# A change to a kernel

A Trainium2 kernel in raw Bass for eight cores. Each change is traced through the code before it is run; then its result is given, and at the end why.

## The reference

~~~python
import math
import jax, jax.numpy as jnp
from jax import lax
import numpy as np
D_MODEL = 1024
BATCH = 4
SEQ = 4096
DEPTH = 1
MEM_LEN = 256
HEAD_DIM = 64
N_Q_HEADS = 8
N_KV_HEADS = 2
GROUP = N_Q_HEADS // N_KV_HEADS
WINDOW = 128
BLOCK = 128
ATTN_W = N_Q_HEADS * HEAD_DIM
KV_W = N_KV_HEADS * HEAD_DIM
CONV_W = D_MODEL // 2
CONV_K = 31
N_CROSS_HEADS = 4
CROSS_HEAD_DIM = 128
CROSS_W = N_CROSS_HEADS * CROSS_HEAD_DIM
N_BRANCH = 3
RMS_EPS = 1e-6
LN_EPS = 1e-5
NEG_BIG = -1e30
SPLIT_SIZES = [ATTN_W, KV_W, KV_W, ATTN_W, 2 * CONV_W, CONV_W, CROSS_W, CROSS_W, N_BRANCH * D_MODEL]
IN_W = sum(SPLIT_SIZES)
SPLIT_POINTS = [int(v) for v in np.cumsum(SPLIT_SIZES)[:-1]]
ALIBI_SLOPES = np.array([2.0 ** (-8.0 * (i + 1) / N_Q_HEADS) for i in range(N_Q_HEADS)], dtype=np.float32)
kernel_name = "hybrid_swa_conformer_conv_memxattn_gated"
def rmsnorm(x, g):
    xf = x.astype(jnp.float32)
    y = xf * lax.rsqrt(jnp.mean(xf * xf, axis=-1, keepdims=True) + RMS_EPS)
    return (y * g.astype(jnp.float32)).astype(x.dtype)
def layernorm(x, g, b):
    xf = x.astype(jnp.float32)
    mu = jnp.mean(xf, axis=-1, keepdims=True)
    var = jnp.mean(jnp.square(xf - mu), axis=-1, keepdims=True)
    y = (xf - mu) * lax.rsqrt(var + LN_EPS)
    return (y * g.astype(jnp.float32) + b.astype(jnp.float32)).astype(x.dtype)
def _band(t, nb):
    B = t.shape[0]
    pad = jnp.zeros((B, BLOCK) + t.shape[2:], t.dtype)
    tp = jnp.concatenate([pad, t], axis=1).reshape((B, nb + 1, BLOCK) + t.shape[2:])
    return jnp.concatenate([tp[:, :-1], tp[:, 1:]], axis=2)
def sliding_window_attention(q, k, v, pos, sinks):
    B, S = q.shape[0], q.shape[1]
    nb = S // BLOCK
    qb = q.reshape(B, nb, BLOCK, N_KV_HEADS, GROUP, HEAD_DIM)
    kw = _band(k, nb)
    vw = _band(v, nb)
    pad_pos = jnp.broadcast_to(pos[:, :1] - (WINDOW + 1), (B, BLOCK))
    pos_p = jnp.concatenate([pad_pos, pos], axis=1).reshape(B, nb + 1, BLOCK)
    kpos = jnp.concatenate([pos_p[:, :-1], pos_p[:, 1:]], axis=2)
    qpos = pos.reshape(B, nb, BLOCK)
    delta = qpos[:, :, :, None] - kpos[:, :, None, :]
    allowed = (delta >= 0) & (delta < WINDOW)
    scale = 1.0 / math.sqrt(HEAD_DIM)
    s = jnp.einsum('bnqhgd,bnkhd->bnhgqk', qb, kw).astype(jnp.float32) * scale
    slopes = jnp.asarray(ALIBI_SLOPES).reshape(N_KV_HEADS, GROUP)
    s = s - slopes[None, None, :, :, None, None] * delta[:, :, None, None, :, :].astype(jnp.float32)
    s = jnp.where(allowed[:, :, None, None, :, :], s, NEG_BIG)
    sink = jnp.broadcast_to(sinks.astype(jnp.float32).reshape(N_KV_HEADS, GROUP)[None, None, :, :, None, None],
                            s.shape[:-1] + (1,))
    p = jax.nn.softmax(jnp.concatenate([s, sink], axis=-1), axis=-1)[..., :-1]
    o = jnp.einsum('bnhgqk,bnkhd->bnqhgd', p.astype(v.dtype), vw)
    return o.reshape(B, S, ATTN_W)
def conformer_conv(u, b_glu, w_dw, b_dw, ln_g, ln_b):
    u = u + b_glu
    a = u[..., :CONV_W] * jax.nn.sigmoid(u[..., CONV_W:])
    c = lax.conv_general_dilated(a, w_dw, window_strides=(1,), padding=[(CONV_K - 1, 0)],
                                 dimension_numbers=('NWC', 'WIO', 'NWC'),
                                 feature_group_count=CONV_W) + b_dw
    return jax.nn.silu(layernorm(c, ln_g, ln_b))
def memory_cross_attention(qc, mem_n, w_mem_kv):
    B, S = qc.shape[0], qc.shape[1]
    kv = mem_n @ w_mem_kv
    km = kv[..., :CROSS_W].reshape(B, MEM_LEN, N_CROSS_HEADS, CROSS_HEAD_DIM)
    vm = kv[..., CROSS_W:].reshape(B, MEM_LEN, N_CROSS_HEADS, CROSS_HEAD_DIM)
    q = qc.reshape(B, S, N_CROSS_HEADS, CROSS_HEAD_DIM)
    s = jnp.einsum('bshd,bmhd->bhsm', q, km).astype(jnp.float32) / math.sqrt(CROSS_HEAD_DIM)
    p = jax.nn.softmax(s, axis=-1)
    o = jnp.einsum('bhsm,bmhd->bshd', p.astype(vm.dtype), vm)
    return o.reshape(B, S, CROSS_W)
def setup_inputs(seed: int = 0) -> dict:
    key = jax.random.key(seed)
    ks = jax.random.split(key, 20)
    nrm = lambda k, shape, fan_in: jax.random.normal(k, shape, jnp.float32) * (fan_in ** -0.5)
    x = jax.random.normal(ks[0], (BATCH, SEQ, D_MODEL), jnp.float32)
    mem = jax.random.normal(ks[1], (BATCH, MEM_LEN, D_MODEL), jnp.float32)
    offset = jax.random.randint(ks[2], (BATCH, 1), 0, 1024, dtype=jnp.int32)
    positions = offset + jnp.arange(SEQ, dtype=jnp.int32)[None, :]
    return {
        "x": x,
        "mem": mem,
        "positions": positions,
        "norm_g": 1.0 + 0.02 * jax.random.normal(ks[3], (DEPTH, D_MODEL), jnp.float32),
        "w_in": nrm(ks[4], (DEPTH, D_MODEL, IN_W), D_MODEL),
        "attn_sinks": 0.5 * jax.random.normal(ks[5], (DEPTH, N_Q_HEADS), jnp.float32),
        "w_o_attn": nrm(ks[6], (DEPTH, ATTN_W, D_MODEL), ATTN_W),
        "b_glu": 0.02 * jax.random.normal(ks[7], (DEPTH, 2 * CONV_W), jnp.float32),
        "w_dw": nrm(ks[8], (DEPTH, CONV_K, 1, CONV_W), CONV_K),
        "b_dw": 0.02 * jax.random.normal(ks[9], (DEPTH, CONV_W), jnp.float32),
        "ln_g": 1.0 + 0.02 * jax.random.normal(ks[10], (DEPTH, CONV_W), jnp.float32),
        "ln_b": 0.02 * jax.random.normal(ks[11], (DEPTH, CONV_W), jnp.float32),
        "w_pw": nrm(ks[12], (DEPTH, CONV_W, D_MODEL), CONV_W),
        "b_pw": 0.02 * jax.random.normal(ks[13], (DEPTH, D_MODEL), jnp.float32),
        "mem_norm_g": 1.0 + 0.02 * jax.random.normal(ks[14], (DEPTH, D_MODEL), jnp.float32),
        "w_mem_kv": nrm(ks[15], (DEPTH, D_MODEL, 2 * CROSS_W), D_MODEL),
        "w_o_cross": nrm(ks[16], (DEPTH, CROSS_W, D_MODEL), CROSS_W),
        "w_out": nrm(ks[17], (DEPTH, D_MODEL, D_MODEL), D_MODEL),
        "final_norm_g": 1.0 + 0.02 * jax.random.normal(ks[18], (D_MODEL,), jnp.float32),
    }
def reference(x, mem, positions, norm_g, w_in, attn_sinks, w_o_attn, b_glu, w_dw, b_dw,
              ln_g, ln_b, w_pw, b_pw, mem_norm_g, w_mem_kv, w_o_cross, w_out, final_norm_g):
    B, S = x.shape[0], x.shape[1]
    for l in range(DEPTH):
        h = rmsnorm(x, norm_g[l])
        proj = h @ w_in[l]
        (q, k, v, g_attn, u_conv, g_conv, q_cross, g_cross, merge) = jnp.split(proj, SPLIT_POINTS, axis=-1)
        a = sliding_window_attention(q.reshape(B, S, N_Q_HEADS, HEAD_DIM),
                                     k.reshape(B, S, N_KV_HEADS, HEAD_DIM),
                                     v.reshape(B, S, N_KV_HEADS, HEAD_DIM),
                                     positions, attn_sinks[l])
        y_attn = (a * jax.nn.silu(g_attn)) @ w_o_attn[l]
        c = conformer_conv(u_conv, b_glu[l], w_dw[l], b_dw[l], ln_g[l], ln_b[l])
        y_conv = (c * jax.nn.silu(g_conv)) @ w_pw[l] + b_pw[l]
        mem_n = rmsnorm(mem, mem_norm_g[l])
        m = memory_cross_attention(q_cross, mem_n, w_mem_kv[l])
        y_cross = (m * jax.nn.silu(g_cross)) @ w_o_cross[l]
        gates = jax.nn.sigmoid(merge).reshape(B, S, N_BRANCH, D_MODEL)
        merged = gates[:, :, 0] * y_attn + gates[:, :, 1] * y_conv + gates[:, :, 2] * y_cross
        x = x + merged @ w_out[l]
    return rmsnorm(x, final_norm_g)
~~~

## The kernel

This version passes the check below. Parts that the changes do not touch are left out, as marked.

~~~python
import contextlib
import math
import numpy as np
import concourse.bass as bass
import concourse.mybir as mybir
from concourse.bass_utils import run_bass_kernel_spmd
DT = mybir.dt
ALU = mybir.AluOpType
AF = mybir.ActivationFunctionType
F32 = DT.float32
BF = DT.bfloat16
I32 = DT.int32
ESZ = {DT.float32: 4, DT.bfloat16: 2, DT.int32: 4}
D_MODEL = 1024
# ... lines 15 to 17 left out
NTOK = 2048
HALO = 128
NT = NTOK + HALO
KC = 8
CONV_K = 31
CH = CONV_K - 1
RMS_EPS = 1e-6
# ... lines 25 to 27 left out
TG = 512
NTG = NTOK // TG
C_GX = 0
C_GM = 8
# ... lines 32 to 37 left out
C_HV = C_SINK + 4
C_WR = C_HV + 4
NCONST = C_WR + 128
# ... lines 41 to 55 left out
class _Op:
    __slots__ = ("idx", "eng", "emit", "deps", "signal", "sigval", "sem", "inc")
    def __init__(self, idx, eng, emit):
        self.idx = idx
        self.eng = eng
# ... lines 61 to 66 left out
class Prog:
# ... lines 68 to 88 left out
        for lo, hi in _ap_runs(ap):
# ... lines 90 to 93 left out
    def add(self, eng, emit, reads=(), writes=(), dsem=None, final=False):
        idx = len(self.ops)
        op = _Op(idx, eng, emit)
        if dsem is not None:
# ... lines 98 to 128 left out
        for d in deps:
            p = self.ops[d]
            if p.sem is not None:
# ... lines 132 to 141 left out
        if final:
            self.final_waits.append(idx)
        return idx
    def emit_all(self):
        nc = self.nc
        counts = {}
        for op in self.ops:
            if op.signal:
                s = op.sem if op.sem is not None else op.eng
# ... lines 151 to 153 left out
        with contextlib.ExitStack() as st:
            sems = {n: st.enter_context(nc.semaphore("s_" + n)) for n in sem_names}
# ... lines 156 to 158 left out
            def run(engname, e):
                seen = {}
                for op in ops:
# ... lines 162 to 164 left out
                    for d in op.deps:
                        p = ops[d]
                        s = p.sem if p.sem is not None else p.eng
# ... lines 168 to 175 left out
                    if op.signal:
                        s = op.sem if op.sem is not None else op.eng
# ... lines 178 to 186 left out
            def _(e):
                run("pe", e)
            @block.scalar
            def _(e):
                run("act", e)
            @block.vector
            def _(e):
                run("dve", e)
            @block.gpsimd
            def _(e):
                run("pool", e)
            @block.sync
            def _(e):
                run("sp", e)
class Arena:
    def __init__(self, nc, nbytes):
        self.t = nc.alloc_sbuf_tensor("arena", [128, nbytes // 4], F32)
        self.nbytes = nbytes
        self.cur = 0
        self.limit = nbytes
    def view(self, off, shape, dtype):
        es = ESZ[dtype]
        n = 1
        for s in shape:
            n *= s
        nb = n * es
        assert off % 4 == 0 and nb % 4 == 0, (off, nb)
        assert off + nb <= self.nbytes, (off, nb, self.nbytes)
        ap = self.t[:, off // 4:(off + nb) // 4]
        if dtype != F32:
            ap = ap.bitcast(dtype)
        if len(shape) == 2:
            ap = ap.rearrange("p (a b) -> p a b", a=shape[0])
        elif len(shape) == 3:
            ap = ap.rearrange("p (a b c) -> p a b c", a=shape[0], b=shape[1])
        return ap
    def alloc(self, shape, dtype):
        es = ESZ[dtype]
        n = 1
        for s in shape:
            n *= s
        nb = (n * es + 63) // 64 * 64
        off = self.cur
        assert off + nb <= self.limit, ("arena overflow", off, nb, self.limit)
        self.cur += nb
        return self.view(off, shape, dtype)
def build_program():
    nc = bass.Bass("TRN2", target_bir_lowering=False)
    def din(name, shape, dtype=F32):
        return nc.dram_tensor(name, list(shape), dtype, kind="ExternalInput").ap()
    xT_d = din("xT", [KC, 128, NT])
    xtok_d = din("xtok", [NTOK, D_MODEL])
    memT_d = din("memT", [KC, 128, 256])
    consts_d = din("consts", [128, NCONST])
# ... lines 241 to 247 stand in the diff
    out_d = nc.dram_tensor("out", [NTOK, D_MODEL], F32, kind="ExternalOutput").ap()
    A = Arena(nc, ARENA)
    psum = nc.alloc_psum_tensor("psum", [128, 4096], F32)
    def bank(b, lo=0, hi=512):
        return psum[:, b * 512 + lo:b * 512 + hi]
    P = Prog(nc)
    hTh = A.alloc([KC, HALO], BF)
    hT_off = A.cur
    hT = [A.alloc([KC, TG], BF) for _ in range(NTG)]
    gA_off = A.cur
# ... lines 258 to 262 left out
    consts = A.alloc([NCONST], F32)
    fg = A.alloc([D_MODEL], F32)
    ident = A.alloc([128], BF)
    ones_bf = A.alloc([128], BF)
    onesm_bf = A.alloc([128], BF)
    ones_f = A.alloc([128], F32)
    esink = A.alloc([4], F32)
    E32 = A.alloc([32], BF)
    hb2 = A.alloc([4], F32)
    kmT = A.alloc([4, 256], BF)
    vm = A.alloc([2, 512], BF)
    nhvB = A.alloc([2], F32)
    epsT = A.alloc([2], F32)
    mhalf = A.alloc([4], F32)
# ... lines 277 to 282 stand in the diff
        return A.view(R0 + off, shape, dtype)
    mw = [view(s * SLAB, [KC, 512], BF) for s in range(5)]
    tm = [None, view(40960, [TG], F32), view(43008, [TG], F32)]
    merged_a = view(46592, [KC, TG], BF)
    sg = [view(54784 + s * 2048, [TG], F32) for s in range(3)]
    tm[0] = view(54784 + 6144, [TG], F32)
    mw.append(view(62976, [KC, 512], BF))
    wout = [view(62976 + SLAB + s * SLAB, [KC, 512], BF) for s in range(2)]
    junk = view(87552, [D_MODEL], BF)
    wo3 = [view(89600 + s * SLAB, [4, 1024], BF) for s in range(3)]
# ... lines 293 to 299 stand in the diff
    XS = 75264
    CP = 32
    RW = 544
    Rt = view(0, [4, 4, RW], BF)
    ytmp = [view(17408 + s * 2048, [TG], F32) for s in range(2)]
    stmp = [view(21504 + s * 1024, [TG], BF) for s in range(2)]
    cfp = view(23552, [4, TG], F32)
    cbf = view(31744, [4, TG], BF)
    csq = view(35840, [4, TG], BF)
    m2 = view(39936, [TG], F32)
    var = view(41984, [TG], F32)
    rsl = view(44032, [TG], F32)
    w_ul = view(XS, [KC, 512], BF)
    w_ug = view(XS + SLAB, [KC, 512], BF)
    w_gc = view(XS + 2 * SLAB, [KC, 512], BF)
    aT = view(XS + 3 * SLAB, [4, CP + NTOK], BF)
    wmem_sb = A.view(gC_off, [KC, 1024], BF)
    sig = [A.view(gC_off + 12288 + s * 2048, [TG], F32) for s in range(2)]
    Lw = A.view(gX_off, [128, 32], BF)
    memT = A.view(gX_off + 8192, [KC, 256], F32)
    sgc = [A.view(gX_off + 8192 + s * 4096, [4, TG], BF) for s in range(2)]
    def region(lo, hi):
        A.cur = lo
        A.limit = hi
    def ccol(c, n=1):
        return consts[:, c:c + n]
    def mm(out, lhsT, rhs, start, stop, tile_position=None):
        if tile_position is None:
            P.add("pe", lambda e: e.matmul(out, lhsT=lhsT, rhs=rhs, start=start, stop=stop),
                  reads=[lhsT, rhs], writes=[out])
        else:
            P.add("pe", lambda e: e.matmul(out, lhsT=lhsT, rhs=rhs, start=start, stop=stop, tile_position=tile_position),
                  reads=[lhsT, rhs], writes=[out])
    def act(out, in_, func, bias=None, scale=None, accum_out=None, extra_reads=()):
# ... lines 334 to 348 left out
    def tt(eng, out, in0, in1, op):
        P.add(eng, lambda e: e.tensor_tensor(out=out, in0=in0, in1=in1, op=op), reads=[in0, in1], writes=[out])
    def ts(eng, out, in0, s1, op0, s2=None, op1=None):
        rd = [in0]
        if not isinstance(s1, float):
            rd.append(s1)
        if s2 is not None and not isinstance(s2, float):
            rd.append(s2)
        if op1 is None:
            P.add(eng, lambda e: e.tensor_scalar(out=out, in0=in0, scalar1=s1, scalar2=None, op0=op0), reads=rd, writes=[out])
        else:
            P.add(eng, lambda e: e.tensor_scalar(out=out, in0=in0, scalar1=s1, scalar2=s2, op0=op0, op1=op1), reads=rd, writes=[out])
    def stt(eng, out, in0, scalar, in1, op0, op1):
        rd = [in0, in1]
        if not isinstance(scalar, float):
            rd.append(scalar)
        P.add(eng, lambda e: e.scalar_tensor_tensor(out=out, in0=in0, scalar=scalar, in1=in1, op0=op0, op1=op1),
              reads=rd, writes=[out])
    def copy(eng, out, in_):
        P.add(eng, lambda e: e.tensor_copy(out=out, in_=in_), reads=[in_], writes=[out])
    def memset(eng, out, val):
        P.add(eng, lambda e: e.memset(out, val), writes=[out])
    def dma(eng, out, in_, sem, final=False, after=()):
        P.add(eng, lambda e: e.dma_start(out=out, in_=in_), reads=[in_] + list(after), writes=[out], dsem=sem, final=final)
    def inproj(ps, wsl, unit, src):
        for kc in range(KC):
            mm(ps, wsl[:, kc, unit * 128:(unit + 1) * 128], src[:, kc, :], kc == 0, kc == KC - 1)
    pjn = [0]
    pj = [[6, 7]]
    def next_pj():
        b = pj[0][pjn[0] % len(pj[0])]
        pjn[0] += 1
# ... lines 381 to 388 stand in the diff
    vtok = A.alloc([17, 128], BF)
    expT = [[A.alloc([512], BF) for _ in range(2)] for _ in range(2)]
    bias_prev = A.alloc([2, 512], BF)
    bias_cur = A.alloc([2, 512], BF)
    bias_halo = A.alloc([2, 512], BF)
# ... lines 394 to 416 stand in the diff
    memset("pool", ones_f, 1.0)
    memset("pool", epsT[:, 0:1], RMS_EPS)
    memset("pool", epsT[:, 1:2], LN_EPS)
    memset("pool", mhalf, -0.5)
    memset("pool", ones_bf, 1.0)
    memset("pool", onesm_bf, 1.0 / 512.0)
    P.add("pool", lambda e: e.affine_select(out=ident, in_=ones_bf, pattern=[[-1, 128]], compare_op=ALU.is_equal,
                                             fill=0.0, base=0, channel_multiplier=1), reads=[ones_bf], writes=[ident])
# ... lines 425 to 457 stand in the diff
        ts("dve", m1, d, 0.0, ALU.is_lt, BIG, ALU.mult)
        tt("dve", dm, m1, d, ALU.add)
        ts("dve", m2, d, 128.0, ALU.is_ge, BIG, ALU.mult)
        tt("dve", dm, dm, m2, ALU.add)
        if halo:
            ts("dve", dm, dm, nhvB[:, 0:1], ALU.add)
        for g in range(2):
            for j in range(4):
                ts("dve", dst[:, g, j * 128:(j + 1) * 128], dm, -8.0 * SLOPES[4 * g + j], ALU.mult)
    def u_k(tg):
        b = next_pj()
        inproj(bank(b), w_kv[:, :, 0:128], 0, hT[tg])
        copy("dve", kT[:, HALO + tg * TG:HALO + (tg + 1) * TG], bank(b))
    def u_v(tg):
        b = next_pj()
        for ti in range(4):
            for kc in range(KC):
                mm(bank(b, ti * 128, (ti + 1) * 128), hT[tg][:, kc, ti * 128:(ti + 1) * 128], w_kv[:, kc, 128:256],
                   kc == 0, kc == KC - 1)
        copy("dve", vtok[:, 1 + tg * 4:5 + tg * 4, :], bank(b).rearrange("p (a b) -> p a b", a=4))
    def u_halo():
        b = next_pj()
        inproj(bank(b, 0, 128), w_kv[:, :, 0:128], 0, hTh)
        for kc in range(KC):
            mm(bank(b, 128, 256), hTh[:, kc, :], w_kv[:, kc, 128:256], kc == 0, kc == KC - 1)
        copy("dve", kT[:, 0:HALO], bank(b, 0, 128))
# ... lines 484 to 494 stand in the diff
        q = qT[tg % 2]
        for kcb in range(2):
            bsrc = bias_cur if kcb == 1 else (bias_halo if B == 0 else bias_prev)
            for g in range(2):
                mm(bank(2 * kcb + g), ident, bsrc[:, g, :], True, False)
        for kcb in range(2):
            kcol = B * 128 + kcb * 128
            for g in range(2):
                mm(bank(2 * kcb + g).rearrange("p (a b) -> p a b", a=4), kT[g * 64:(g + 1) * 64, kcol:kcol + 128],
                   q[g * 64:(g + 1) * 64, :, bl * 128:(bl + 1) * 128], False, True, tile_position=(64 * g, 0))
# ... lines 505 to 507 left out
    def attend(B):
        tg, bl = B // 4, B % 4
        for kcb in range(2):
            for g in range(2):
                mm(bank(5)[g * 64:(g + 1) * 64, :], ones_bf[:, 0:64], expT[g][kcb], kcb == 0, kcb == 1,
                   tile_position=(0, 64 * g))
        for kcb in range(2):
            for g in range(2):
                mm(bank(4)[g * 64:(g + 1) * 64, :], vtok[:, B + kcb, g * 64:(g + 1) * 64], expT[g][kcb],
                   kcb == 0, kcb == 1, tile_position=(0, 64 * g))
        tt("dve", lsum, bank(5), esB, ALU.add)
        act(lsum, lsum, AF.Ln)
        act(lsum, lsum, AF.Exp, scale=-1.0)
        s3 = sgT[tg % 2][:, :, bl * 128:(bl + 1) * 128]
# ... lines 522 to 536 stand in the diff
            mm(bank(b, 0, 256), wmem_sb[:, kc, hd * 128:(hd + 1) * 128], memn[:, kc, :], kc == 0, kc == KC - 1)
        copy("dve", kmT[:, hd, :], bank(b, 0, 256))
    def mem_v(mc):
        b = next_pj()
        for kc in range(KC):
            mm(bank(b), memn[:, kc, mc * 128:(mc + 1) * 128], wmem_sb[:, kc, 512:1024], kc == 0, kc == KC - 1)
        copy("dve", vm[:, mc, :], bank(b))
    def glu_halo():
        for c in range(4):
            b = next_pj()
            for kc in range(KC):
                mm(bank(b, 0, CH), w_ug[:, kc, c * 128:(c + 1) * 128], hTh[:, kc, HALO - CH:HALO], kc == 0, kc == KC - 1)
            for kc in range(KC):
                mm(bank(b, 128, 128 + CH), w_ul[:, kc, c * 128:(c + 1) * 128], hTh[:, kc, HALO - CH:HALO], kc == 0, kc == KC - 1)
            s_ = sig[c % 2]
            act(s_[:, 0:CH], bank(b, 0, CH), AF.Tanh, bias=hb2[:, c:c + 1], scale=0.5)
            ts("dve", s_[:, 0:CH], s_[:, 0:CH], 1.0, ALU.add, 0.5, ALU.mult)
            stt("dve", ytmp[0][:, 0:CH], bank(b, 128, 128 + CH), ccol(C_BGLU + c), s_[:, 0:CH], ALU.add, ALU.mult)
            ts("dve", aT[:, c, CP - CH:CP], ytmp[0][:, 0:CH], ccol(C_HV), ALU.mult)
    def glu(tg, c):
        b = next_pj()
        inproj(bank(b), w_ug, c, hT[tg])
        s_ = sig[c % 2]
        act(s_, bank(b), AF.Tanh, bias=hb2[:, c:c + 1], scale=0.5)
        ts("dve", s_, s_, 1.0, ALU.add, 0.5, ALU.mult)
        b2 = next_pj()
        inproj(bank(b2), w_ul, c, hT[tg])
        stt("dve", aT[:, c, CP + tg * TG:CP + (tg + 1) * TG], bank(b2), ccol(C_BGLU + c), s_, ALU.add, ALU.mult)
    def relayout(tg, cp):
        s0 = CP - CH + tg * TG
        for m in range(4):
            for r in range(4):
                L_ = 540 if r < 3 else 539
                dma("sp", Rt[r * 32:(r + 1) * 32, 2 * cp:2 * cp + 2, m, 0:L_],
                    aT[m * 32:(m + 1) * 32, 2 * cp:2 * cp + 2, s0 + r:s0 + r + L_], "R%d_%d_%d" % (cp, m, r))
    def u_gc(tg, c):
        b = next_pj()
# ... lines 574 to 580 stand in the diff
                   jj == 0, jj == 7, tile_position=(0, 32 * m))
        act(csq[:, c, :], bank(cb), AF.Square, bias=ccol(C_BDW + c))
        act(cbf[:, c, :], bank(cb), AF.Identity, bias=ccol(C_BDW + c))
        ts("dve", cfp[:, c, :], bank(cb), ccol(C_BDW + c), ALU.add)
    def ln_stats():
        for c in range(4):
            mm(bank(2), onesm_bf, cbf[:, c, :], c == 0, c == 3)
        for c in range(4):
            mm(bank(3), onesm_bf, csq[:, c, :], c == 0, c == 3)
# ... lines 590 to 592 left out
        act(var, var, AF.Ln, bias=epsT[:, 1:2])
        act(rsl, var, AF.Exp, scale=-0.5)
    def ln_chunk(tg, c):
        y = ytmp[c % 2]
        s2 = stmp[c % 2]
        tt("dve", y, cfp[:, c, :], bank(2), ALU.subtract)
        tt("dve", y, y, rsl, ALU.mult)
        act(s2, y, AF.Silu, bias=ccol(C_LNB + c), scale=ccol(C_LNG + c))
        tt("dve", gC[tg][:, c, :], s2, sgc[tg % 2][:, c, :], ALU.mult)
    inv_sqrt_d = 1.0 / math.sqrt(128.0)
    def u_qc(tg, hd):
        b = next_pj()
        inproj(bank(b), w_qc, hd, hT[tg])
        copy("dve", qcT[tg % 2][:, hd, :], bank(b))
# ... lines 607 to 613 stand in the diff
            mm(bank(mc), kmT[:, hd, mc * 128:(mc + 1) * 128], qcT[tg % 2][:, hd, :], True, True)
            act(ex[hd % 2][mc], bank(mc), AF.Exp, scale=inv_sqrt_d)
    def x_attend(H):
        tg, hd = H // 4, H % 4
        ob, smb = (4, 5) if H % 2 == 0 else (2, 3)
        for mc in range(2):
# ... lines 620 to 638 stand in the diff
            stt("dve", tm[i], bank(by), ccol(C_BPW + c), s_, ALU.add, ALU.mult)
        else:
            tt("dve", tm[i], bank(by), s_, ALU.mult)
        if i == 1:
            tt("pool", tm[0], tm[0], tm[1], ALU.add)
        if i == 2:
            tt("dve", merged[tg][:, c, :], tm[0], tm[2], ALU.add)
    def zview(kind, tg, half=0):
# ... lines 647 to 650 left out
    zbuf = [zview("a", 0), zview("c", 0), zview("x", 0), zview("a", 0),
# ... lines 652 to 656 left out
    def out_a(t, zb):
        tg, ti = t // 4, t % 4
        for nh in range(2):
            for kc in range(KC):
                mm(bank(zb + nh), merged[tg][:, kc, ti * 128:(ti + 1) * 128], wout[nh][:, kc, :], kc == 0, kc == KC - 1)
        z = zbuf[t]
        tt("dve", z, psum[:, zb * 512:(zb + 2) * 512], z, ALU.add)
        act(junk, z, AF.Square, accum_out=ssq[:, t:t + 1])
        ts("pool", msq[:, t:t + 1], ssq[:, t:t + 1], 1.0 / D_MODEL, ALU.mult, RMS_EPS, ALU.add)
        tt("pool", rsf[:, t:t + 1], msq[:, t:t + 1], mhalf[:, 0:1], ALU.pow)
    def out_b(t):
# ... lines 668 to 673 stand in the diff
    build_bias(bias_cur, 128, 258, False)
# ... lines 675 to 817 stand in the diff
        if t >= 0:
            out_b(t)
    done_b = 0
    k = 0
    while nxt[0] < len(order):
        tg, c, i = order[nxt[0]]
        if c == 0 and i == 0 and tg > 0:
            for t in range(0, 3) if tg == 1 else range(4 * (tg - 1), 4 * tg):
                xtok_load(t)
        merge_item(k % 3, 3 + k % 3)
# ... lines 828 to 830 left out
        if tg > 0 and i == 0 and c % 2 == 0 and c > 0:
            out_b(4 * (tg - 1) + c // 2 - 1)
            if tg == 1 and c == 2:
                xtok_load(3)
        if tg > 1 and i == 0 and c == 0:
            out_b(4 * (tg - 1) - 1)
    for t in range(12, 16):
        xtok_load(t)
    out_b(11)
    out_a(12, 6)
    out_a(13, 0)
# ... lines 842 to 850 stand in the diff
    n = w.shape[1]
    return np.ascontiguousarray(w.reshape(kc, 128, n).transpose(1, 0, 2))
def _prep_inputs(x, mem, positions, norm_g, w_in, attn_sinks, w_o_attn, b_glu, w_dw, b_dw, ln_g, ln_b,
                 w_pw, b_pw, mem_norm_g, w_mem_kv, w_o_cross, w_out, final_norm_g):
    f32 = np.float32
    x = np.asarray(x, f32)
    mem = np.asarray(mem, f32)
    positions = np.asarray(positions, np.int32)
# ... lines 859 to 867 stand in the diff
    cols.append(2816 + np.arange(512))
    cols.append(3328 + np.arange(512))
    mg = []
    for c in range(8):
        for i in range(3):
            mg.append(3840 + i * 1024 + c * 128 + np.arange(128))
    mg = np.concatenate(mg)
    for s in range(6):
        cols.append(mg[s * 512:(s + 1) * 512])
    win = np.stack([_kmajor(W[:, cc], KC) for cc in cols], axis=0)
    wo3 = np.stack([_kmajor(np.asarray(w, f32)[0], 4) for w in (np.asarray(w_o_attn)[:, heads], w_pw, w_o_cross)], axis=0)
    wout = _kmajor(np.asarray(w_out, f32)[0], KC)
    wmem = _kmajor(np.asarray(w_mem_kv, f32)[0], KC)
# ... lines 881 to 887 left out
    for cg in range(16):
# ... lines 889 to 901 left out
    fg = np.repeat(np.asarray(final_norm_g, f32)[None, :], 128, axis=0)
    in_maps = []
    for core in range(NCORES):
# ... lines 905 to 907 left out
        if st > 0:
            xh = x[b, st - HALO:st]
            ph = positions[b, st - HALO:st]
            hv = 1.0
        else:
            xh = np.zeros((HALO, D_MODEL), f32)
            ph = np.zeros((HALO,), np.int32)
            hv = 0.0
        xcat = np.concatenate([xh, xo], axis=0)
        xT = np.ascontiguousarray(xcat.T).reshape(KC, 128, NT)
        memT = np.ascontiguousarray(mem[b].T).reshape(KC, 128, 256)
        cst = cbase.copy()
        cst[:, C_HV] = hv
        pos = np.zeros((128, NPOS), np.int32)
        pos[:, 0:128] = positions[b, st:st + 128][None, :]
        pos[:, 128:256] = positions[b, st + 128:st + 256][None, :]
        pos[:, 256] = ph
# ... lines 925 to 931 stand in the diff
    in_maps = _prep_inputs(**inputs)
    if "nc" not in _CACHE:
        _CACHE["nc"] = build_program()
    nc = _CACHE["nc"]
    res = run_bass_kernel_spmd(nc, in_maps, core_ids=list(range(NCORES)))
    out = np.empty((BATCH, SEQ, D_MODEL), np.float32)
    for core in range(NCORES):
# ... lines 939 to 942 left out
~~~

## The check

Each version is built for the chip and then run in the instruction-level simulator with its race detector on. The run must end, and the outputs must be finite and agree with the reference within bounds. A version can fail by a data race, a semaphore race, a deadlock, NaN or inf, wrong values, a read of memory that it has not written, or a refusal by the build. The simulator fills memory that was never written with NaN and refuses most reads of bytes that still belong to an earlier tile.

## Change 1, to the kernel above

~~~diff
--- before.py
+++ after.py
@@ -241,7 +241,8 @@
     fg_d = din("fg", [128, D_MODEL])
     pos_d = din("pos", [128, NPOS], I32)
     wkv_d = din("wkv", [128, KC, 256])
-    win_d = din("win", [13, 128, KC, 512])
+    wqg_d = din("wqg", [4, 128, KC, 256])
+    win_d = din("win", [11, 128, KC, 512])
     wo3_d = din("wo3", [3, 128, 4, 1024])
     wout_d = din("wout", [128, KC, 1024])
     wmem_d = din("wmem", [128, KC, 1024])
@@ -277,6 +278,7 @@
     ssq = A.alloc([16], F32)
     msq = A.alloc([16], F32)
     rsf = A.alloc([16], F32)
+    ssh = A.alloc([2], F32)
     R0 = A.cur
     SLAB = 8192
     def view(off, shape, dtype):
@@ -293,7 +295,8 @@
     w_qc = view(46592, [KC, 512], BF)
     w_gx = view(54784, [KC, 512], BF)
     qcT = [view(62976, [4, TG], BF), view(71168, [4, TG], BF)]
-    sgx = [view(67072, [4, TG], BF), view(75264, [4, TG], BF)]
+    xgx = view(67072, [4, TG], BF)
+    egx = view(75264, [4, TG], BF)
     ex = [[view(79360 + (2 * a + m) * 1024, [TG], BF) for m in range(2)] for a in range(2)]
     lx = view(83456, [TG], F32)
     tx = view(85504, [TG], F32)
@@ -381,8 +384,8 @@
         return b
     region(R0, A.nbytes)
     w_kv = A.alloc([KC, 256], BF)
-    w_q = A.alloc([KC, 512], BF)
-    w_ga = A.alloc([KC, 512], BF)
+    w_q = [A.alloc([KC, 256], BF) for _ in range(2)]
+    w_ga = [A.alloc([KC, 256], BF) for _ in range(2)]
     qT = [A.alloc([4, TG], BF) for _ in range(2)]
     sgT = [A.alloc([4, TG], BF) for _ in range(2)]
     kT = A.alloc([NT], BF)
@@ -394,23 +397,23 @@
     esB = A.alloc([512], F32)
     lsum = A.alloc([512], F32)
     tmul = A.alloc([512], F32)
-    sq = [A.alloc([640], BF) for _ in range(2)]
-    rstd = [A.alloc([640], F32), A.alloc([512], F32)]
+    rstd = [A.alloc([512], F32) for _ in range(2)]
+    rstdh = A.alloc([HALO], F32)
     memn = A.alloc([KC, 256], BF)
-    sqm = [A.alloc([256], BF) for _ in range(2)]
     rm = A.alloc([256], F32)
-    assert A.cur == R0 + XS, (A.cur - R0, XS)
-    xs = [A.alloc([KC, 640], F32), A.alloc([KC, 512], F32)]
-    A.cur = R0 + XS + 20480
+    assert A.cur <= R0 + XS, (A.cur - R0, XS)
+    A.cur = R0 + XS
+    xs = [A.alloc([KC, 512], F32) for _ in range(2)]
+    xh = A.alloc([KC, HALO], F32)
+    A.cur = R0 + XS + 16384
     posi = A.alloc([NPOS], I32)
     posf = A.alloc([NPOS], F32)
     dtmp = [A.alloc([128], F32) for _ in range(4)]
     dma("sp", consts, consts_d, "consts")
-    blocks = [(0, 640), (640, 1152), (1152, 1664), (1664, 2176)]
     def xload(bi, after=()):
-        c0, c1 = blocks[bi]
+        c0 = HALO + bi * TG
         for kc in range(KC):
-            dma("sp", xs[bi % 2][:, kc, 0:c1 - c0], xT_d[kc, :, c0:c1], "xs%d_%d" % (bi % 2, kc),
+            dma("sp", xs[bi % 2][:, kc, :], xT_d[kc, :, c0:c0 + TG], "xs%d_%d" % (bi % 2, kc),
                 after=after if kc == 0 else ())
     dma("sp", posi, pos_d, "pos")
     xload(0)
@@ -425,33 +428,34 @@
     tt("pool", E32, ident[:, 0:32], ident[:, 32:64], ALU.add)
     tt("pool", E32, E32, ident[:, 64:96], ALU.add)
     tt("pool", E32, E32, ident[:, 96:128], ALU.add)
-    dma("pool", w_kv, wkv_d, "w_kv", after=[xs[0][:, 3, :]])
-    dma("pool", w_q, win_d[0], "w_q", after=[xs[0][:, 7, :]])
-    dma("pool", w_ga, win_d[1], "w_ga", after=[w_q])
+    dma("pool", w_kv, wkv_d, "w_kv", after=[xs[0][:, 5, :]])
+    dma("pool", w_q[0], wqg_d[0], "w_q0")
+    dma("pool", w_q[1], wqg_d[1], "w_q1")
+    dma("pool", w_ga[0], wqg_d[2], "w_ga0")
+    dma("pool", w_ga[1], wqg_d[3], "w_ga1")
+    for kc in range(KC):
+        dma("sp", xh[:, kc, :], xT_d[kc, :, 0:HALO], "xh%d" % kc, after=[w_kv] if kc == 0 else ())
+    xload(1, after=[w_q[1]])
     ts("dve", hb2, ccol(C_BGLU + 4, 4), 0.5, ALU.mult)
     act(esink, ccol(C_SINK, 4), AF.Exp)
-    def rms_stats(bi, sq_eng, pieces):
-        c0, c1 = blocks[bi]
-        w = c1 - c0
-        sl = bi % 2
+    def squares(eng, dst, src):
         for kc in range(KC):
-            if sq_eng == "act":
-                act(sq[kc % 2][:, 0:w], xs[sl][:, kc, 0:w], AF.Square)
+            if eng == "act":
+                act(dst[:, kc, :], src[:, kc, :], AF.Square)
             else:
-                tt(sq_eng, sq[kc % 2][:, 0:w], xs[sl][:, kc, 0:w], xs[sl][:, kc, 0:w], ALU.mult)
-            for b, lo, hi in pieces:
-                mm(bank(b, 0, hi - lo), ones_bf, sq[kc % 2][:, lo:hi], kc == 0, kc == KC - 1)
-        for b, lo, hi in pieces:
-            act(rstd[sl][:, lo:hi], bank(b, 0, hi - lo), AF.Ln, bias=epsT[:, 0:1], scale=1.0 / D_MODEL)
-        act(rstd[sl][:, 0:w], rstd[sl][:, 0:w], AF.Exp, scale=-0.5)
+                tt(eng, dst[:, kc, :], src[:, kc, :], src[:, kc, :], ALU.mult)
+    def stats(ps, src, out):
+        for kc in range(KC):
+            mm(ps, ones_bf, src[:, kc, :], kc == 0, kc == KC - 1)
+        act(out, ps, AF.Ln, bias=epsT[:, 0:1], scale=1.0 / D_MODEL)
+        act(out, out, AF.Exp, scale=-0.5)
+    def normed(dst, src, col, rs, kcs=range(KC)):
+        for kc in kcs:
+            stt("dve", dst[:, kc, :], src[:, kc, :], ccol(col + kc), rs, ALU.mult, ALU.mult)
+    def rms_stats(bi):
+        stats(bank(next_pj()), hT[bi], rstd[bi % 2])
     def rms_apply(bi, kcs):
-        sl = bi % 2
-        h0 = HALO if bi == 0 else 0
-        for kc in kcs:
-            stt("dve", hT[bi][:, kc, :], xs[sl][:, kc, h0:h0 + TG], ccol(C_GX + kc), rstd[sl][:, h0:h0 + TG], ALU.mult, ALU.mult)
-    def rms_apply_halo():
-        for kc in range(KC):
-            stt("dve", hTh[:, kc, :], xs[0][:, kc, 0:HALO], ccol(C_GX + kc), rstd[0][:, 0:HALO], ALU.mult, ALU.mult)
+        normed(hT[bi], xs[bi % 2], C_GX, rstd[bi % 2], kcs)
     def build_bias(dst, qcols, kcol, halo):
         d, m1, dm, m2 = dtmp
         ts("dve", d, posf[:, qcols:qcols + 128], posf[:, kcol:kcol + 1], ALU.subtract)
@@ -484,11 +488,10 @@
         copy("dve", vtok[:, 0, :], bank(b, 128, 256))
     def u_q(tg, c):
         b = next_pj()
-        inproj(bank(b), w_q, c, hT[tg])
+        inproj(bank(b), w_q[c // 2], c % 2, hT[tg])
         copy("dve", qT[tg % 2][:, c, :], bank(b))
-    def u_ga(tg, c):
-        b = next_pj()
-        inproj(bank(b), w_ga, c, hT[tg])
+    def u_ga(tg, c, b):
+        inproj(bank(b), w_ga[c // 2], c % 2, hT[tg])
         act(sgT[tg % 2][:, c, :], bank(b), AF.Silu)
     def scores(B):
         tg, bl = B // 4, B % 4
@@ -522,15 +525,10 @@
         v3 = lambda a: a.rearrange("p (a b) -> p a b", a=4)
         tt("dve", v3(tmul), v3(lsum), s3, ALU.mult)
         tt("dve", gA[tg][:, :, bl * 128:(bl + 1) * 128], v3(bank(4)), v3(tmul), ALU.mult)
-    def mem_stats():
-        b = next_pj()
-        for kc in range(KC):
-            tt("pool", sqm[kc % 2], memT[:, kc, :], memT[:, kc, :], ALU.mult)
-            mm(bank(b, 0, 256), ones_bf, sqm[kc % 2], kc == 0, kc == KC - 1)
-        act(rm, bank(b, 0, 256), AF.Ln, bias=epsT[:, 0:1], scale=1.0 / D_MODEL)
-        act(rm, rm, AF.Exp, scale=-0.5)
-        for kc in range(KC):
-            stt("dve", memn[:, kc, :], memT[:, kc, :], ccol(C_GM + kc), rm, ALU.mult, ALU.mult)
+    def mem_norm():
+        b = next_pj()
+        stats(bank(b, 0, 256), memn, rm)
+        normed(memn, memT, C_GM, rm)
     def mem_k(hd):
         b = next_pj()
         for kc in range(KC):
@@ -574,7 +572,7 @@
         inproj(bank(b), w_gc, c, hT[tg])
         act(sgc[tg % 2][:, c, :], bank(b), AF.Silu)
     def conv(c):
-        cb = c % 2
+        cb = (0, 1, 4, 0)[c]
         for jj in range(8):
             for m in range(4):
                 mm(bank(cb)[m * 32:(m + 1) * 32, :], Lw[:, (4 * c + m) * 8 + jj, :], Rt[:, c, m, 4 * jj:4 * jj + TG],
@@ -607,7 +605,8 @@
     def u_gx(tg, hd):
         b = next_pj()
         inproj(bank(b), w_gx, hd, hT[tg])
-        act(sgx[tg % 2][:, hd, :], bank(b), AF.Silu)
+        copy("dve", xgx[:, hd, :], bank(b))
+        act(egx[:, hd, :], bank(b), AF.Exp, scale=-1.0)
     def x_scores(H):
         tg, hd = H // 4, H % 4
         for mc in range(2):
@@ -620,19 +619,25 @@
             mm(bank(smb), ones_bf, ex[hd % 2][mc], mc == 0, mc == 1)
         for mc in range(2):
             mm(bank(ob), vm[:, mc, hd * 128:(hd + 1) * 128], ex[hd % 2][mc], mc == 0, mc == 1)
-        act(lx, bank(smb), AF.Ln)
+        stt("dve", lx, egx[:, hd, :], 1.0, bank(smb), ALU.add, ALU.mult)
+        act(lx, lx, AF.Ln)
         act(lx, lx, AF.Exp, scale=-1.0)
-        tt("dve", tx, lx, sgx[tg % 2][:, hd, :], ALU.mult)
+        tt("dve", tx, lx, xgx[:, hd, :], ALU.mult)
         tt("dve", gX[tg][:, hd, :], bank(ob), tx, ALU.mult)
     gsrc = [gA, gC, gX]
     merged = [merged_a, A.view(hT_off, [KC, TG], BF), merged_a, A.view(hT_off, [KC, TG], BF)]
     sgn = [0]
-    def item(tg, c, i, bg, by):
+    def item(tg, c, i, bg, by, by_exp=False):
         u = 3 * c + i
         inproj(bank(bg), mw[u // 4], u % 4, hT[tg])
         s_ = sg[sgn[0] % 3]
         sgn[0] += 1
-        act(s_, bank(bg), AF.Sigmoid)
+        if by_exp:
+            act(s_, bank(bg), AF.Exp, scale=-1.0)
+            act(s_, s_, AF.Ln, bias=ones_f[:, 0:1])
+            act(s_, s_, AF.Exp, scale=-1.0)
+        else:
+            act(s_, bank(bg), AF.Sigmoid)
         for k4 in range(4):
             mm(bank(by), wo3[i][:, k4, c * 128:(c + 1) * 128], gsrc[i][tg][:, k4, :], k4 == 0, k4 == 3)
         if i == 1:
@@ -668,6 +673,22 @@
         z = zbuf[t]
         stt("dve", z, z, rsf[:, t:t + 1], fg, ALU.mult, ALU.mult)
         dma("pool", out_d[t * 128:(t + 1) * 128, :], z, "out%d" % t, final=True)
+    def out_last(t, zb):
+        tg, ti = t // 4, t % 4
+        z = zbuf[t]
+        for nh in range(2):
+            for kc in range(KC):
+                mm(bank(zb + nh), merged[tg][:, kc, ti * 128:(ti + 1) * 128], wout[nh][:, kc, :], kc == 0, kc == KC - 1)
+            zh = z[:, nh * 512:(nh + 1) * 512]
+            tt("dve", zh, bank(zb + nh), zh, ALU.add)
+            act(junk[:, 0:512], zh, AF.Square, accum_out=ssh[:, nh:nh + 1])
+        tt("pool", ssq[:, t:t + 1], ssh[:, 0:1], ssh[:, 1:2], ALU.add)
+        ts("pool", msq[:, t:t + 1], ssq[:, t:t + 1], 1.0 / D_MODEL, ALU.mult, RMS_EPS, ALU.add)
+        tt("pool", rsf[:, t:t + 1], msq[:, t:t + 1], mhalf[:, 0:1], ALU.pow)
+        for nh in range(2):
+            zh = z[:, nh * 512:(nh + 1) * 512]
+            stt("dve", zh, zh, rsf[:, t:t + 1], fg[:, nh * 512:(nh + 1) * 512], ALU.mult, ALU.mult)
+            dma(("sp", "pool")[nh], out_d[t * 128:(t + 1) * 128, nh * 512:(nh + 1) * 512], zh, "out%d_%d" % (t, nh), final=True)
     copy("dve", posf, posi)
     ts("dve", nhvB[:, 0:1], ccol(C_HV), -BIG, ALU.mult, BIG, ALU.add)
     build_bias(bias_prev, 128, 257, False)
@@ -675,143 +696,138 @@
     build_bias(bias_halo, 0, 256, True)
     for c in range(4):
         ts("dve", esB[:, c * 128:(c + 1) * 128], ones_f, esink[:, c:c + 1], ALU.mult)
-    rms_stats(0, "act", [(0, 0, 128), (1, 128, 640)])
+    pj[0] = [0, 1, 2, 3, 4, 5, 6, 7]
+    squares("act", hT[0], xs[0])
+    rms_stats(0)
     rms_apply(0, range(KC))
     u_k(0)
     u_v(0)
-    rms_apply_halo()
+    for c in range(4):
+        u_q(0, c)
+    squares("act", hTh, xh)
+    stats(bank(next_pj(), 0, HALO), hTh, rstdh)
+    normed(hTh, xh, C_GX, rstdh)
+    for c in range(4):
+        u_ga(0, c, next_pj())
     u_halo()
-    xload(1, after=[w_ga])
-    xload(2)
+    xload(2, after=[w_ga[1]])
     for kc in range(KC):
         dma("sp", memT[:, kc, :], memT_d[kc], "memT%d" % kc)
-    for c in range(4):
-        u_q(0, c)
-    tt("pool", Lw, E32.unsqueeze(1).to_broadcast([128, 128, 32]),
-       consts[:, C_WR:C_WR + 128].unsqueeze(2).to_broadcast([128, 128, 32]), ALU.mult)
-    for c in range(4):
-        u_ga(0, c)
-    def pj_stats(bi, eng):
-        rms_stats(bi, eng, [(next_pj(), 0, 512)])
-    def slot(B):
-        tg, bl = B // 4, B % 4
-        n = tg + 1
-        if B == 0:
-            pj_stats(1, "pool")
-            rms_apply(1, range(KC))
-            xload(3)
-        elif B == 1:
-            u_k(1)
-            u_v(1)
-            u_q(1, 0)
-            u_q(1, 1)
-            dma("pool", wmem_sb[:, :, 0:512], wmem_d[:, :, 0:512], "wmemA")
-            dma("pool", wmem_sb[:, :, 512:1024], wmem_d[:, :, 512:1024], "wmemB")
-        elif B == 2:
-            u_q(1, 2)
-            u_q(1, 3)
-            pj_stats(2, "pool")
-            rms_apply(2, range(0, 2))
-        elif tg < 3 and bl == 0:
-            u_k(n)
-            u_v(n)
-            u_q(n, 0)
-            if tg == 1:
-                mem_stats()
-        elif tg < 3 and bl == 1:
-            for c in range(1, 4):
-                u_q(n, c)
-            if tg == 1:
-                pj_stats(3, "pool")
-                rms_apply(3, range(0, 2))
-        elif tg < 3 and bl == (3 if tg == 0 else 2):
-            if n + 1 < NTG:
-                rms_apply(n + 1, range(2, 8))
-            for c in range(4):
-                u_ga(n, c)
-        elif B == 7:
-            for hd in range(4):
-                mem_k(hd)
-            dma("pool", w_ug, win_d[3], "w1")
-            dma("pool", w_ul, win_d[2], "w2")
-            dma("pool", w_gc, win_d[4], "w0")
-        elif B == 11:
-            for mc in range(2):
-                mem_v(mc)
-            memset("pool", Rt[:, :, :, RW - 8:RW], 0.0)
-            memset("pool", aT[:, :, 0:CP - CH], 0.0)
-        elif B == 12:
-            glu_halo()
-            glu(0, 0)
-        elif B == 13:
-            glu(0, 1)
-            relayout(0, 0)
-            u_gc(0, 0)
-        elif B == 14:
-            glu(0, 2)
-            u_gc(0, 1)
-        elif B == 15:
-            glu(0, 3)
-            relayout(0, 1)
-            u_gc(0, 2)
-            u_gc(0, 3)
+    squares("pool", hT[1], xs[1])
+    pj[0] = [6, 7]
+    def lw_part(k):
+        for cg in range(8 * k, 8 * k + 8):
+            tt("pool", Lw[:, cg * 8:(cg + 1) * 8, :], E32.unsqueeze(1).to_broadcast([128, 8, 32]),
+               consts[:, C_WR + cg * 8:C_WR + (cg + 1) * 8].unsqueeze(2).to_broadcast([128, 8, 32]), ALU.mult)
+    def load_mem():
+        dma("pool", wmem_sb[:, :, 0:512], wmem_d[:, :, 0:512], "wmemA")
+        dma("pool", wmem_sb[:, :, 512:1024], wmem_d[:, :, 512:1024], "wmemB")
+    def load_conv():
+        dma("pool", w_ug, win_d[1], "w1")
+        dma("pool", w_ul, win_d[0], "w2")
+        dma("pool", w_gc, win_d[2], "w0")
+    def clear_pads():
+        memset("pool", Rt[:, :, :, RW - 8:RW], 0.0)
+        memset("pool", aT[:, :, 0:CP - CH], 0.0)
+    fill = {
+        1: [lambda: rms_stats(1), lambda: squares("pool", hT[2], xs[0])],
+        2: [lambda: u_k(1), lambda: u_v(1)],
+        3: [lambda: u_q(1, 0), lambda: u_q(1, 1), lambda: u_q(1, 2), lambda: u_q(1, 3), lambda: rms_stats(2)],
+        4: [lambda: u_k(2), lambda: u_q(2, 0)],
+        5: [lambda: u_v(2), lambda: u_q(2, 1)],
+        6: [lambda: u_q(2, 2), lambda: rms_stats(3)],
+        7: [lambda: u_q(2, 3), lambda: mem_norm()],
+        8: [lambda: u_k(3), lambda: u_q(3, 0)],
+        9: [lambda: u_v(3), lambda: u_q(3, 1)],
+        10: [lambda: u_q(3, 2)],
+        11: [lambda: u_q(3, 3)],
+        12: [lambda: mem_k(0), lambda: mem_k(1)],
+        13: [lambda: mem_k(2), lambda: mem_k(3)],
+        14: [lambda: mem_v(0)],
+        15: [lambda: mem_v(1)],
+    }
+    post = {
+        1: [lambda: rms_apply(1, range(8)), lambda: xload(3)],
+        3: [lambda: rms_apply(2, range(0, 8)), lambda: squares("pool", hT[3], xs[1]), load_mem],
+        4: [lambda: squares("pool", memn, memT)],
+        6: [lambda: rms_apply(3, range(0, 4)), lambda: lw_part(0)],
+        7: [lambda: rms_apply(3, range(4, 8)), load_conv],
+        9: [lambda: lw_part(1)],
+        11: [clear_pads],
+    }
     for B in range(4 * NTG):
         scores(B)
-        slot(B)
+        for f in fill.get(B, ()):
+            f()
         attend(B)
-    pj[0] = [4, 5, 6, 7]
-    dma("pool", w_qc, win_d[5], "w3")
-    dma("pool", w_gx, win_d[6], "w4")
+        for f in post.get(B, ()):
+            f()
+        if B % 4 == 3 and B < 12:
+            for c in range(4):
+                u_ga(B // 4 + 1, c, (2, 3, 6, 7)[c])
+    pj[0] = [6, 7, 0, 1, 2, 3]
+    dma("pool", w_qc, win_d[3], "w3")
+    dma("pool", w_gx, win_d[4], "w4")
+    glu_halo()
+    glu(0, 0)
+    glu(0, 1)
+    relayout(0, 0)
+    glu(0, 2)
+    glu(0, 3)
+    relayout(0, 1)
+    for c in range(4):
+        u_gc(0, c)
+    pj[0] = [5, 6, 7]
     for tg in range(NTG):
         nx = tg + 1
-        if nx < NTG:
-            fill = [[lambda: glu(nx, 0)], [lambda: glu(nx, 1), lambda: relayout(nx, 0)], [lambda: glu(nx, 2)],
-                    [lambda: glu(nx, 3), lambda: relayout(nx, 1)]]
-            late = [lambda c=c: u_gc(nx, c) for c in range(4)]
-        else:
-            fill = [[lambda: u_qc(0, 0), lambda: u_qc(0, 1)], [lambda: u_qc(0, 2)], [lambda: u_qc(0, 3)], []]
-            late = [lambda c=c: u_gx(0, c) for c in range(4)]
         for c in range(4):
             conv(c)
-            for f in fill[c]:
-                f()
+            if nx < NTG:
+                glu(nx, c)
+                if c % 2 == 1:
+                    relayout(nx, c // 2)
+            elif c < 2:
+                u_qc(0, 2 * c)
+                u_qc(0, 2 * c + 1)
+            else:
+                u_gx(0, 2 * c - 4)
+                u_gx(0, 2 * c - 3)
         ln_stats()
         ln_head()
         for c in range(4):
-            late[c]()
+            if nx < NTG:
+                u_gc(nx, c)
+            else:
+                u_qc(1, c)
             ln_chunk(tg, c)
     pj[0] = [6, 7]
     for s in range(2):
-        dma("pool", mw[s], win_d[7 + s], "mw%d" % s)
+        dma("pool", mw[s], win_d[5 + s], "mw%d" % s)
     dma("pool", wo3[0], wo3_d[0], "wo3_0")
     dma("pool", wo3[1], wo3_d[1], "wo3_1")
     dma("pool", wo3[2], wo3_d[2], "wo3_2")
     for s in range(2, 5):
-        dma("pool", mw[s], win_d[7 + s], "mw%d" % s)
+        dma("pool", mw[s], win_d[5 + s], "mw%d" % s)
     dma("sp", fg, fg_d, "fg")
     order = [(tg, c, i) for tg in range(NTG) for c in range(KC) for i in range(3)]
     nxt = [0]
-    def merge_item(bg, by):
-        item(*order[nxt[0]], bg, by)
+    def merge_item(bg, by, by_exp=False):
+        item(*order[nxt[0]], bg, by, by_exp)
         nxt[0] += 1
-    pending = None
     for H in range(4 * NTG):
         tg, hd = H // 4, H % 4
         x_scores(H)
-        if pending is not None:
-            x_attend(pending)
-        pending = H
-        if tg + 1 < NTG:
-            for k in ((0, 1), (2,), (3,), ())[hd]:
-                u_qc(tg + 1, k)
-            if hd == 3:
-                for k in range(4):
-                    u_gx(tg + 1, k)
-        else:
+        if H > 0:
+            x_attend(H - 1)
+            if (H - 1) // 4 + 1 < NTG:
+                u_gx((H - 1) // 4 + 1, (H - 1) % 4)
+        if tg + 2 < NTG:
+            u_qc(tg + 2, hd)
+        elif tg == NTG - 1:
             for k in range((2, 1, 1, 2)[hd]):
-                merge_item(6, 7)
-    x_attend(pending)
-    dma("pool", mw[5], win_d[12], "mw5")
+                merge_item(6, 7, True)
+    x_attend(4 * NTG - 1)
+    dma("pool", mw[5], win_d[10], "mw5")
     for s in range(2):
         dma("pool", wout[s], wout_d[:, :, s * 512:(s + 1) * 512], "wout%d" % s)
     def pend(t):
@@ -842,9 +858,8 @@
     out_b(12)
     out_a(14, 2)
     out_b(13)
-    out_a(15, 4)
     out_b(14)
-    out_b(15)
+    out_last(15, 4)
     P.emit_all()
     return nc
 def _kmajor(w, kc):
@@ -859,9 +874,8 @@
     W = np.asarray(w_in, f32)[0]
     heads = np.concatenate([np.concatenate([c * 64 + np.arange(64), (4 + c) * 64 + np.arange(64)]) for c in range(4)])
     wkv = _kmajor(W[:, 512:768], KC)
+    wqg = np.stack([_kmajor(W[:, o + heads[h * 256:(h + 1) * 256]], KC) for o in (0, 768) for h in range(2)], axis=0)
     cols = []
-    cols.append(heads)
-    cols.append(768 + heads)
     cols.append(1280 + np.arange(512))
     cols.append(1792 + np.arange(512))
     cols.append(2304 + np.arange(512))
@@ -925,7 +939,7 @@
         pos[:, 257] = positions[b, st:st + 128]
         pos[:, 258] = positions[b, st + 128:st + 256]
         in_maps.append({"xT": xT, "xtok": np.ascontiguousarray(xo), "memT": memT, "consts": cst, "pos": pos,
-                        "fg": fg, "wkv": wkv, "win": win, "wo3": wo3, "wout": wout, "wmem": wmem})
+                        "fg": fg, "wkv": wkv, "wqg": wqg, "win": win, "wo3": wo3, "wout": wout, "wmem": wmem})
     return in_maps
 _CACHE = {}
 def kernel(**inputs):
~~~

### Trace

**Step 1. Hunks in order.**
- DRAM: `wqg_d` [4,128,KC,256] is added and `win_d` shrinks from 13 slabs to 11.
- `ssh` [2] F32 is added before `R0`.
- `sgx` is replaced by single buffers `xgx` (67072) and `egx` (75264).
- `w_q` and `w_ga` become two halves each.
- `sq` and `sqm` go, `rstd` shrinks, and `rstdh` and `xh` appear. `xs` becomes two 16384-byte slots, and `A.cur = R0 + XS + 16384` precedes `posi`, `posf` and `dtmp`.
- `xload` now covers 512 columns per block.
- Weight DMAs are re-chained, `xh` loads are added, and `xload(1, after=[w_q[1]])` moves up.
- Squares go into `hT`, `hTh` and `memn`; helpers are `squares`, `stats`, `normed`.
- `u_q`, `u_ga`, `mem_norm`, conv banks (0,1,4,0), `u_gx`, `x_attend` and `item` change.
- `out_last` stores the last token tile in halves.
- The schedule is rewritten with `fill` and `post`, and `win_d` indices drop by 2.
- The host builds `wqg`.

**Step 2. Weight indices.** The host drops two entries from `cols`, so old slab 2 is new slab 0. `load_conv` uses 1, 0, 2 for 3, 2, 4; `w_qc` and `w_gx` use 3 and 4; `mw[s]` uses `5 + s`, and `mw[5]` uses 10. The halves of `wqg` come as `for o in (0, 768) for h in range(2)`: q0, q1, ga0, ga1, matching the four DMAs. `w_q[c // 2], c % 2` picks columns 128·(c%2) of half c//2. All agree.

**Step 3. Squares in place of the result.** Do the squares in `hT[bi]` outlive their use? `stats` reads them on PE, then `rms_apply` overwrites from `xs[bi % 2]`. Trip 2: squares of `xs[0]` at B=1, `rms_stats(2)` at B=3, apply after B=3, `u_k(2)` at B=4. Trip 3: `xload(3)` after B=1, squares after B=3, stats at B=6, applies after 6 and 7, `u_k(3)` at B=8. Consistent in program order.

**Step 4. The arena at XS.** `xs[0]` has 8·512·4 = 16384 bytes and takes XS to XS+16384. `xs[1]` takes XS+16384 to XS+32768, and `xh` the next 4096. Then `A.cur = R0 + XS + 16384` puts `posi` exactly at the start of `xs[1]`. `NPOS` is on a line left out, but column 258 is written, so at least 259 words are needed: 1036 bytes, rounded to at least 1088. `posf` follows at 1088 and the four `dtmp` buffers at 2176 to 4224 (for 259). These bytes are chunks kc = 0, 1 and the front of 2 of `xs[1]`, at 2048 bytes each.

The old layout also laid `posi` over `xs[1]`, at 20480. Who fills `xs[1]`, and when? In the old code `xload(1, after=[w_ga])` stood after `build_bias` and `rms_apply_halo()`. In the new code the order is:
- `dma("sp", posi, pos_d, "pos")`, then `xload(0)`;
- the weight DMAs, the `xh` loads, and `xload(1, after=[w_q[1]])`;
- only later, after the helper definitions, `copy("dve", posf, posi)` and the `build_bias` calls.

Does anything consume `posi` before `xload(1)`? The intervening lines are `xload(0)`, memsets, ident, E32, weight DMAs and the `xh` loads; none names it. So `xload(1)` overwrites `posi` in program order, and the copy reads what that DMA left.

**Step 5. Does recorded dependency tracking rescue it?** `P.add` records reads and writes in program order. The copy reads bytes last written by `xload(1)`, so a dependency can only make it wait for the wrong data. The SP issue order is also posi, xs[0], xh, xs[1]. No race is needed: the recorded program itself is wrong.

**Step 6. Values.** `posi` is now fp32 activations read as int32: about +1.0e9 for a positive x near 1 and about −1.1e9 for a negative one. `posf` gets these magnitudes, and `d` in `build_bias` is either a difference within one sign or about ±2.1e9 between signs.

`ts("dve", m1, d, 0.0, ALU.is_lt, BIG, ALU.mult)` then `dm = m1 + d`. The value of `BIG` is on an omitted line. If `BIG` is below about 2e9, d = −2.1e9 leaves `dm` negative, and `dst = dm * (-8 * slope)` is a huge positive bias. That goes through `mm(..., ident, bsrc...)` into the scores, and the exponential is inf. The column sum is inf, `lsum` goes Ln inf, then Exp(−inf) = 0, and `tmul` is 0. Bank 4 holds inf or NaN, and the product into `gA` is NaN, which flows to the output.

**Step 7. The reverse damage.** `copy` and `build_bias` also write `posf` and `dtmp` into `xs[1]` after block 1 arrived. `squares("pool", hT[1], xs[1])` then squares values of 1e9 and of `BIG` itself. If `BIG` is near 1e30, the square overflows to inf, the mean is inf and the rsqrt chain gives 0, so block 1 has an inf on the way while masked scores stay finite. For a middle `BIG` everything is finite but wrong. Either way the result cannot match.

**Step 8. Remaining places.**
- `x_attend`: `(egx + 1) * sum`, Ln, Exp(−1), times `xgx` gives silu over sum. One PSUM tensor operand is used, which is legal on VectorE.
- `xgx[:, hd]` is rewritten by `u_gx((H-1)//4+1, (H-1)%4)` after `x_attend(H-1)` reads it. `u_qc(tg+2, hd)` follows `x_scores(H)`, the reader of that slot.
- `sg` lies over `w_gx` (54784). The first `merge_item` is at H=12, after `u_gx(3, 3)`; order holds.
- `egx` lies over `w_ul` at 75264. `glu(3, c)` ends at tg=2 and `u_gx(0, 0)` comes at tg=3.
- Conv bank 4 is outside `pj` [5,6,7] and the stats banks 2 and 3.
- `sig` in gC[3]'s bytes is last used by `glu(3, 3)`, before `ln_chunk(3, ·)` writes them.
- `out_last` writes `ssh[:, 0:1]` and `[:, 1:2]` before the add, and both halves of z are stored.

**Step 9. Forecast.** The certain fault is the moved `xload(1)` over `posi`, met on every schedule as garbage positions. The open point is whether it shows as non-finite or merely wrong: a small `BIG` gives inf in the exponent and NaN in the output, a very large one an inf in the squares of block 1, and only a middle one stays finite. Non-finite values are the likelier first report, with plain wrong values close behind.

Verdict before the run: it produces NaN or inf (chance of passing: 3 in 100).

### Result

The version produced NaN or inf.

~~~text
NonfiniteError: arena has 30841 nonfinite elements, 47.05963134765625%
~~~

## Trying a fix

Steps 4 and 7 found it: 47.06% of 65536 is near 240 of 512 columns, the masks in chunk 1 of `xs[1]`, likely squared to inf. `posi` needs bytes outside `xs` and `xh`. Likewise `clear_pads` writes `Rt` over `w_ga` before `u_ga(3, c)`; it must follow.

~~~diff
--- before.py
+++ after.py
@@ -406,5 +406,4 @@
     xs = [A.alloc([KC, 512], F32) for _ in range(2)]
     xh = A.alloc([KC, HALO], F32)
-    A.cur = R0 + XS + 16384
     posi = A.alloc([NPOS], I32)
     posf = A.alloc([NPOS], F32)
@@ -754,5 +753,5 @@
         7: [lambda: rms_apply(3, range(4, 8)), load_conv],
         9: [lambda: lw_part(1)],
-        11: [clear_pads],
+        12: [clear_pads],
     }
     for B in range(4 * NTG):
~~~

Position buffers now follow `xh` at XS+36864 and, with 1088 bytes each for `posi` and `posf`, end at XS+41088, below the end of `aT` at XS+41216, so the arena should hold them. `clear_pads` moves behind the last reader of `w_ga` and stays ahead of `relayout`. The space total rests on `NPOS`, likely 259. A further fault in the rewritten schedule that the non-finite values hid remains the main risk. Chance of passing: 89 in 100.

The patched version passed the check.

The pass bears out that separate bytes for `posi`, `posf` and `dtmp` cure the non-finite values; the patched version was not run on a chip. The early `xload(1)` and its overlap stay, at the price of arena space behind `xh`. That this space suffices rested on left-out `NPOS` and arena size, and the build accepted it.

## Why change 1 failed

Dependencies here come from the recorded order over shared bytes. A reader recorded after a second writer gets the second writer's data, so order alone cannot rescue `posi`. Before the change, `xload(1, after=[w_ga])` was recorded behind `build_bias`. A chip would run the same order and get wrong positions too (not run).

The second fault has the same rule. The pads of `Rt` are 16 bytes at the end of each 1088-byte row. Four of them fall in `w_ga[0]` (bytes 12288 to 16384 from `R0`) and one in `w_ga[1]`. At B=11 the `post` list runs before the loop of `u_ga(3, c)`, so those weights are zeroed before their last reader. Before the change `u_ga` for group 3 ran at B=10 and the memset at B=11.

The trace in hindsight. The forecast of non-finite values was right. Step 4 decided it, with step 5 on why tracking does not help. Recounted with 259 columns, its byte ranges hold. Steps 4, 6 and 7 leaned on omitted lines: `NPOS` was only bounded and `BIG` left open. The count of non-finite elements fits step 7's squares with a very large `BIG`, but the pass does not settle that route. Step 8 missed one place: `clear_pads` over `w_ga` at B=11, which comes from the rewritten schedule and not from the moved load.

To carry over. When a load is moved earlier in a kernel that overlays buffers by hand, or a reader is moved later, compute the byte ranges and check that every read and write by the earlier owner of the overlaid bytes is recorded before the next owner's first write; program-order dependency tracking only enforces the order as written.
